# A change to a kernel

A Trainium2 kernel in raw Bass. Each change is traced through the code before it is run; then its result is given, and at the end why.

## The inputs

From the reference program:

~~~python
D_MODEL = 1024
BATCH = 1
SEQ = 1024
DEPTH = 1
CHUNK = 64
PLE_DIM = 256
EPS = 1e-6
LRU_WIDTH = D_MODEL // 2
LRU_BLOCKS = 8
LRU_BLOCK = LRU_WIDTH // LRU_BLOCKS
CONV_WIDTH = 4
LRU_C = 8.0
N_Q_HEADS = 8
N_KV_HEADS = 2
HEAD_DIM = 64
Q_GROUP = N_Q_HEADS // N_KV_HEADS
WINDOW = 128
WINDOW_CHUNKS = WINDOW // CHUNK
ATTN_WIDTH = N_Q_HEADS * HEAD_DIM
KV_WIDTH = N_KV_HEADS * HEAD_DIM
MIX_WIDTH = LRU_WIDTH + ATTN_WIDTH
IN_WIDTH = 2 * LRU_WIDTH + ATTN_WIDTH + 2 * KV_WIDTH
D_FF = 4 * D_MODEL
NEG_INF = -1e30
kernel_name = "hymba_rglru_swa_sink_alibi_block"
_drawn_inputs = setup_inputs
def setup_inputs(seed: int = 0) -> dict:
    key = jax.random.key(seed)
    ks = jax.random.split(key, 24)
    f32 = jnp.float32
    def nrm(k, shape, scale):
        return jax.random.normal(k, shape, f32) * scale
    def gain(k, shape):
        return 1.0 + 0.05 * jax.random.normal(k, shape, f32)
    a0 = jax.random.uniform(ks[10], (DEPTH, LRU_WIDTH), f32, 0.9, 0.999)
    base = a0 ** (1.0 / LRU_C)
    lam = jnp.log(base) - jnp.log1p(-base)
    return {
        "x": nrm(ks[0], (BATCH, SEQ, D_MODEL), 1.0),
        "p": nrm(ks[1], (DEPTH, BATCH, SEQ, PLE_DIM), 1.0),
        "g_mix": gain(ks[2], (DEPTH, D_MODEL)),
        "w_in": nrm(ks[3], (DEPTH, D_MODEL, IN_WIDTH), D_MODEL ** -0.5),
        "w_conv": nrm(ks[4], (DEPTH, CONV_WIDTH, LRU_WIDTH), CONV_WIDTH ** -0.5),
        "b_conv": nrm(ks[5], (DEPTH, LRU_WIDTH), 0.02),
        "w_lru_a": nrm(ks[6], (DEPTH, LRU_BLOCKS, LRU_BLOCK, LRU_BLOCK), LRU_BLOCK ** -0.5),
        "b_lru_a": nrm(ks[7], (DEPTH, LRU_WIDTH), 0.02),
        "w_lru_i": nrm(ks[8], (DEPTH, LRU_BLOCKS, LRU_BLOCK, LRU_BLOCK), LRU_BLOCK ** -0.5),
        "b_lru_i": nrm(ks[9], (DEPTH, LRU_WIDTH), 0.02),
        "lru_lambda": lam,
        "sinks": nrm(ks[11], (DEPTH, N_Q_HEADS), 0.5),
        "g_lru_out": gain(ks[12], (DEPTH, LRU_WIDTH)),
        "g_attn_out": gain(ks[13], (DEPTH, ATTN_WIDTH)),
        "w_out": nrm(ks[14], (DEPTH, MIX_WIDTH, D_MODEL), MIX_WIDTH ** -0.5),
        "g_ffn": gain(ks[15], (DEPTH, D_MODEL)),
        "w_ff1": nrm(ks[16], (DEPTH, D_MODEL, D_FF), D_MODEL ** -0.5),
        "w_ff2": nrm(ks[17], (DEPTH, D_FF, D_MODEL), D_FF ** -0.5),
        "g_ple": gain(ks[18], (DEPTH, D_MODEL)),
        "w_ple_gate": nrm(ks[19], (DEPTH, D_MODEL, D_MODEL), D_MODEL ** -0.5),
        "w_ple_proj": nrm(ks[20], (DEPTH, PLE_DIM, D_MODEL), PLE_DIM ** -0.5),
        "g_final": gain(ks[21], (D_MODEL,)),
    }
def setup_inputs(seed=0):
    import zlib
    import numpy as np
    out = dict(_drawn_inputs(seed))
    spreads = {}
    factors = {'b_lru_a': 21.369, 'b_lru_i': 8.0, 'g_ple': 25.929}
    for name, (base, spread) in spreads.items():
        noise = np.random.default_rng([zlib.crc32(name.encode()), seed]).standard_normal(out[name].shape)
        drawn = base * np.exp(spread * noise) if base else spread * noise
        out[name] = __import__('jax').numpy.asarray(drawn.astype(out[name].dtype))
    for name, factor in factors.items():
        out[name] = (out[name] * factor).astype(out[name].dtype)
    return out
~~~

## The kernel

This version passes the check below. Parts that the changes do not touch are left out, as marked.

~~~python
from contextlib import ExitStack
import numpy as np
import concourse.bass as bass
from concourse import mybir
F32 = mybir.dt.float32
F32R = mybir.dt.float32r
ALU = mybir.AluOpType
ACT = mybir.ActivationFunctionType
AX = mybir.AxisListType
P = 128
SEQ = 1024
D = 1024
KD = D // P
HALF = SEQ // 2
# ... lines 15 to 37 left out
PARTS = ((0, HALF), (HALF, HALF // 2), (HALF + HALF // 2, HALF // 2))
LAST = len(PARTS) - 1
# ... lines 40 to 57 left out
GATE_TOKENS = (PARTS[0], (HALF, HALF), PARTS[1], PARTS[2])
# ... lines 59 to 63 left out
POOL_OUT, DVE_OUT = (6, 7), range(6)
LAST_HALVES = PARTS[LAST][1] // P
# ... lines 66 to 76 left out
def build(nc, x, p, vectors, gates_w, w_in, w_out, w_ff1, w_ff2, w_ple_gate, w_ple_proj, alibi, out):
    ctx = ExitStack()
    with ctx:
# ... lines 80 to 85 left out
        XT, HH, HL, WH, WL, ST = 0, 32 * KB, 64 * KB, 96 * KB, 112 * KB, 128 * KB
        T, Y, G, Q = 144 * KB, 160 * KB, 176 * KB, 192 * KB
        KV = 208 * KB
        xT = at("xT", XT, [P, KD, SEQ])
# ... lines 90 to 136 left out
        r_fin = at("r_fin", KV, [P, SEQ])
# ... lines 138 to 145 left out
        for name, shape in (("r_mix", [P, SEQ]), ("ident", [P, P]), ("ones", [P, P]), ("vec", [P, NVEC]),
# ... lines 147 to 153 left out
        r_mix, ident, ones, vec = (small[n] for n in ("r_mix", "ident", "ones", "vec"))
# ... lines 155 to 158 left out
        (v_mix, v_conv, v_bconv, v_ba, v_bi, v_lam, v_lru, v_att, v_ffn, v_ple, v_fin, sink) = (
            vec[:, VEC[n]] for n in VEC)
        c_tanh, c_exp = lam[:, 4, :], lam[:, 5, :]
        bank = [ctx.enter_context(nc.psum_tensor(f"bank{i}", [P, HALF], F32)) for i in range(8)]
        x_in = [sem(f"x_in{i}") for i in range(8)]
        stage_in = [sem(f"stage_in{i}") for i in range(STAGES)]
        vec_in, gatew_in, bias_in, p_in = sem("vec_in"), sem("gatew_in"), sem("bias_in"), sem("p_in")
# ... lines 166 to 170 left out
        out_ready = [sem(f"out_ready{k}") for k in range(KD)]
# ... lines 172 to 199 left out
        fin_diagonal, fin_spread, fin_kept = (sem(n) for n in ("fin_diagonal", "fin_spread", "fin_kept"))
# ... lines 201 to 203 left out
        def half(hf):
            return slice(hf * HALF, (hf + 1) * HALF)
# ... lines 206 to 240 left out
        def main_bank(g):
            if g < L0:
                if g < 8:
                    return bank[g], None
                return bank[g % IN_BANKS], g - 8 if g < 12 else g - IN_BANKS
            if g < A0:
                i = (g - L0) % OUT_BANKS
                if g - L0 < OUT_BANKS:
                    return bank[i], max(q for q in range(L0) if q % IN_BANKS == i)
                return bank[i], g - OUT_BANKS
            i = A_BANKS[(g - A0) % 4]
            if g - A0 < 4:
                return bank[i], max(q for q in range(L0, A0) if (q - L0) % OUT_BANKS == i) if i < OUT_BANKS else None
            return bank[i], g - 4
        def in_group(g):
            if g < 8:
                return (g % 4) // 2, g // 4, g % 2
            return g // 4, (g % 4) // 2, g % 2
        def gate_block(i, n):
            m = n ^ i
            return slice(m * HD, (m + 1) * HD)
        def place(s):
            return (s % 2, s // 2) if s < 4 else (s // 2, s % 2)
        def piece_free(eng, n):
            if n < 2:
                eng.wait_ge(main_done, 6 + 2 * n)
            elif n < IN_PIECES:
                eng.wait_ge(main_done, 4 * (n + 1))
            elif n < IN_PIECES + 2:
                eng.wait_ge(main_done, L0 + 8 * (n - IN_PIECES + 1))
            else:
                eng.wait_ge(main_done, A0 + 12 + 4 * (n - IN_PIECES - 2))
        def tokens(part):
            return slice(PARTS[part][0], sum(PARTS[part]))
        def span(n):
            return (half(n % 2), HALF) if n < SS_FIN else (tokens(n - SS_FIN), PARTS[n - SS_FIN][1])
        def ring_tile(ring, q):
            return ring[:, q % RING, :] if q < SQ_BY[SS_FIN] else ring[:, q % RING, 0:PARTS[LAST][1]]
        def result(k, part):
            return xT[:, k, tokens(part)]
        def cell(q):
            m, t = CELLS[q]
# ... lines 283 to 292 stand in the diff
            first = tokens(LAST).start + c * P
            return r_fin[:, first:first + P]
        def cell_square(q):
            return sq2[:, (SQ_BY[SS_FIN - 1] + q) % RING, 0:cell(q)[3]]
        def add_square(eng, n, i, ring, total):
            q = SQ_BY[n] - SQ_TILES[n] + i
            if n >= 2 and i == 0:
                eng.wait_ge(ss_done, n - 1)
            eng.wait_ge(sq_done, q + 1)
            if q >= 1:
                eng.wait_ge(sq_used, q)
            dst, src = total[:, span(n)[0]], ring_tile(ring, q)
            if i == 0:
                eng.tensor_copy(dst, src).then_inc(sq_used, 1)
            else:
                eng.tensor_tensor(dst, dst, src, ALU.add).then_inc(sq_used, 1)
        block = ctx.enter_context(nc.Block())
        @block.sync
        def _(sp):
            def load_x(i):
                hf, k = i // 4, 2 * (i % 4)
                sp.dma_start(xT[:, k:k + 2, half(hf)], x.rearrange("(k p) t -> p k t", p=P)[:, k:k + 2, half(hf)]
                             ).then_inc(x_in[i], 16)
            def load_half(s, src):
                if s >= STAGES:
                    sp.wait_ge(w_split, s - STAGES + 1)
                sp.dma_start(stage[:, s % STAGES, :], src).then_inc(stage_in[s % STAGES], 16)
            def load_piece(n, w, i):
# ... lines 321 to 327 stand in the diff
                    x_in[1] if k == 2 else third_x_in, 16)
            for s in range(1, 4):
                if s > 1:
                    load_x(s)
                load_half(s, w_in[place(s)])
            for i in range(4, 8):
                load_x(i)
            for n in range(2, IN_PIECES):
                load_piece(n, w_in, n)
                if n == 2:
                    sp.dma_start(gate_w[:, :, :, :], gates_w).then_inc(gatew_in, 16)
            load_piece(IN_PIECES, w_out, 0)
            sp.wait_ge(y_normed, LT)
            sp.dma_start(bias[:, :], alibi).then_inc(bias_in, 16)
            for i in range(1, OUT_PIECES):
                load_piece(IN_PIECES + i, w_out, i)
            load_piece(FF_FIRST, w_ff1, 0)
            load_piece(FF_FIRST + 1, w_ff2, 0)
            def load_w1(b):
                for h in range(2):
                    sp.dma_start(w_raw[:, FF_FIRST % 2, h * HP:(h + 1) * HP], w_ff1[b, h]).then_inc(w1_in, 16)
            def load_w2(b):
                sp.wait_ge(ff2_done, 16 * b)
                for h in range(2):
                    sp.dma_start(w_raw[:, (FF_FIRST + 1) % 2, h * HP:(h + 1) * HP], w_ff2[b, h]).then_inc(w2_in, 16)
            sp.wait_ge(ff1_done, 4)
            load_w1(1)
            load_w2(1)
            with sp.Fori(2, FF_BLOCKS) as b:
                sp.wait_ge(prod_done, PRODUCTS * b - PRODUCTS)
                load_w1(b)
                load_w2(b)
            sp.wait_ge(prod_done, PRODUCTS * (FF_BLOCKS - 2) + 3)
            sp.dma_start(pT[:, :, :], p.rearrange("(k q) t -> q k t", q=P)).then_inc(p_in, 16)
            for h in range(2):
                sp.dma_start(pw_raw[:, h * HP:(h + 1) * HP], w_ple_proj[0, h]).then_inc(pw_in, 16)
            sp.wait_ge(prod_done, PRODUCTS * (FF_BLOCKS - 2) + 5)
            for i in range(GATE_PIECES):
                load_half(2 * (GATE_FIRST + i), w_ple_gate[i, 0])
                if i == 0:
                    sp.wait_ge(u_scaled, 4 * (FF_BLOCKS - 1))
                load_half(2 * (GATE_FIRST + i) + 1, w_ple_gate[i, 1])
            out_tiles = out.rearrange("(k p) t -> p k t", p=P)
            for part in range(LAST):
                for pair in range(KD // 2):
                    k = 2 * pair
                    sp.wait_ge(out_ready[k], part + 1)
                    sp.wait_ge(out_ready[k + 1], part + 1)
                    sp.dma_start(out_tiles[:, k:k + 2, tokens(part)], result(slice(k, k + 2), part)
                                 ).then_inc(out_done[pair], 16)
            for run in SP_STORES:
                for k in range(run.start, run.stop):
                    sp.wait_ge(out_ready[k], LAST + 1)
                sp.dma_start(out_tiles[:, run, tokens(LAST)], result(run, LAST)).then_inc(last_done, 16)
            for pair in range(KD // 2):
                sp.wait_ge(out_done[pair], 16 * LAST)
            sp.wait_ge(last_done, 16 * (len(SP_STORES) + len(ACT_STORES)))
        @block.gpsimd
        def _(pool):
            pool.memset(ident[:, :], 0.0).then_inc(pool_chain, 1)
            pool.memset(ones[:, :], 1.0).then_inc(consts, 1)
# ... lines 389 to 444 left out
            def w2_low(b):
                for h in range(2):
                    o = slice(h * HP, (h + 1) * HP)
                    pool.wait_ge(w2_high, 2 * b + (h - 1))
                    pool.tensor_tensor(w_lo[:, (FF_FIRST + 1) % 2, o], w_raw[:, (FF_FIRST + 1) % 2, o],
                                       w_hi[:, (FF_FIRST + 1) % 2, o], ALU.subtract).then_inc(w2_split, 1)
            pool.wait_ge(w_split, 2 * FF_FIRST + 3)
            low(2 * FF_FIRST + 3)
            pool.wait_ge(w_split, 2 * FF_FIRST + 4)
            pool.wait_ge(u_sq, RING_FREE + 3)
            pool.wait_ge(u_high, RING_FREE + 3)
            pool.tensor_tensor(u_lo[:, 0, half(1)], usq[:, 0, :], u_hi[:, 0, half(1)], ALU.subtract).then_inc(u_ready, 1)
            w1_low(1)
            pool.wait_ge(t_ready[3], LT)
            w2_low(1)
            w1_low(2)
            with pool.Fori(2, FF_BLOCKS - 1) as b:
                w2_low(b)
                w1_low(b + 1)
            w2_low(FF_BLOCKS - 1)
            sums(SS_PLE, sq2, acc2)
            low(2 * GATE_FIRST)
            low(2 * GATE_FIRST + 1)
            total_rest(pool, SS_PLE)
            low(2 * (GATE_FIRST + 1))
            low(2 * (GATE_FIRST + 1) + 1)
            sums(SS_PLE + 1, sq2, acc2)
            total_rest(pool, SS_PLE + 1)
            def final_add(q):
                m, t, tok, _ = cell(q)
                if m == 0:
                    pool.wait_ge(ss_done, SS_PLE + t + 1)
                pool.wait_ge(sq_done, SQ_BY[SS_FIN - 1] + q + 1)
                pool.wait_ge(sq_used, SQ_BY[SS_FIN - 1] + q)
                dst = acc2[:, tok]
                if m == 0:
                    pool.tensor_copy(dst, cell_square(q)).then_inc(sq_used, 1)
                else:
                    pool.tensor_tensor(dst, dst, cell_square(q), ALU.add).then_inc(sq_used, 1)
            for q in range(len(CELLS) - 2):
                final_add(q)
# ... lines 486 to 491 stand in the diff
        def _(pe):
            def passes(o, whi, wlo, hh, hl, first, last, onto=False):
                pe.matmul(o, whi, hh, start=first, stop=False, skip_group_check=onto)
                pe.matmul(o, whi, hl, start=False, stop=False, skip_group_check=onto)
                return pe.matmul(o, wlo, hh, start=False, stop=last, skip_group_check=onto)
            def group(g, n, kt, m, hf, k_h, h_first, ready, middle=None):
                cols = PIECE // kt
                o, before = main_bank(g)
                o = o[:, :]
                if before is not None:
                    pe.wait_ge(main_free, before + 1)
                for k in range(kt):
                    if ready and k == 0:
                        pe.wait_ge(w_split, 2 * n + 1)
                    if ready and k == kt // 2:
                        pe.wait_ge(w_split, 2 * n + 2)
                    if h_first is not None:
                        pe.wait_ge(h_ready, h_first + k + 1)
                    if middle is not None and k == kt // 2:
                        middle()
                    c = k * cols + m * P
                    sl = [w[:, n % 2, c:c + P] for w in (w_hi, w_lo)]
                    hh, hl = h_hi[:, k_h + k, half(hf)], h_lo[:, k_h + k, half(hf)]
                    last = passes(o, sl[0], sl[1], hh, hl, k == 0, k == kt - 1)
                last.then_inc(main_done, 1)
            def first_half():
                pe.wait_ge(first_high, 1)
                pe.wait_ge(h_high, H_MIX + 1)
                for m in range(2):
                    pe.matmul(bank[m][:, :], w_hi[:, 0, m * P:(m + 1) * P], h_hi[:, 0, half(0)], start=True,
                              stop=False)
                pe.wait_ge(first_low, 1)
                for m in range(2):
                    pe.matmul(bank[m][:, :], w_lo[:, 0, m * P:(m + 1) * P], h_hi[:, 0, half(0)], start=False,
                              stop=False)
                pe.wait_ge(h_ready, H_MIX + 1)
                for m in range(2):
                    pe.matmul(bank[m][:, :], w_hi[:, 0, m * P:(m + 1) * P], h_lo[:, 0, half(0)], start=False,
                              stop=False)
                for s in range(4):
                    n, h = place(s)
# ... lines 533 to 545 left out
            def sum_rows(n, total, b):
                if n >= 1:
                    pe.wait_ge(rms_done, n)
                tok, width = span(n)
                if n in SPLIT_SUMS:
# ... lines 551 to 553 left out
                    pe.matmul(bank[b][:, 0:width], ones_r[:, :], hi, start=True, stop=False)
                    pe.matmul(bank[b][:, 0:width], ones_r[:, :], lo, start=False, stop=True).then_inc(ss_done, 1)
                else:
                    pe.wait_ge(sq_used, SQ_BY[n])
                    pe.matmul(bank[b][:, 0:width], ones[:, :], total[:, tok], start=True, stop=True
# ... lines 559 to 628 left out
            for _ in range(WARM):
                pe.matmul(bank[7][:, 0:P], ones[:, :], ones[:, :], start=True, stop=True)
# ... lines 631 to 672 left out
            n1, n2 = FF_FIRST % 2, (FF_FIRST + 1) % 2
            def product(b, i):
                o = bank[(0, 1, 3, 2, 3, 0, 2)[i]][:, :]
                if i == 4:
                    pe.wait_ge(p5_read, b)
                if i == 5:
                    pe.wait_ge(p1_read, b)
                if i == 6:
                    pe.wait_ge(u3_made, b)
                pe.wait_ge(w1_split, PRODUCTS * b + (i + 1 - PRODUCTS))
                whi, wlo = left(i, w_hi, s_hi), left(i, w_lo, s_lo)
                hh, hl = right(i, h_hi, t_hi), right(i, h_lo, t_lo)
                for k in range(LT):
                    last = passes(o, whi[:, k, :], wlo[:, k, :], hh[:, k, :], hl[:, k, :], i < 4 and k == 0, k == LT - 1,
                                  i >= 4)
                last.then_inc(prod_done, 1)
            def ff2(b):
                for hf in range(2):
                    pe.wait_ge(u_ready, 4 * b + (2 * hf + 2 + RING_FREE))
                    for m in range(KD):
                        q = KD * hf + m
                        o = bank[4 + q % 4][:, :]
                        pe.wait_ge(y_added, 16 * b + (q + 1))
                        for k in range(2):
                            c = k * D + m * P
                            hh, hl = u_hi[:, k, half(hf)], u_lo[:, k, half(hf)]
                            last = passes(o, w_hi[:, n2, c:c + P], w_lo[:, n2, c:c + P], hh, hl, k == 0, k == 1)
                        last.then_inc(ff2_done, 1)
            pe.sem_inc(relu_done, 4)
            pe.sem_inc(y_added, 4)
            pe.wait_ge(rms_done, SS_ATT + 2)
            pe.wait_ge(w_split, 2 * (FF_FIRST + 1))
            for hf in range(2):
                for m in range(2):
                    pe.wait_ge(relu_done, 2 * hf + m + 1)
                pe.wait_ge(main_free, A0 + (14, 16)[hf])
                for k, m in [(k, m) for k in range(KD) for m in range(2)]:
                    if m == 0:
                        pe.wait_ge(ffn_ready, KD * hf + k + 1)
                    c = k * 256 + m * P
                    last = passes(bank[FIRST_FF[2 * hf + m]][:, :], w_hi[:, n1, c:c + P], w_lo[:, n1, c:c + P],
# ... lines 714 to 720 stand in the diff
            ff2(0)
            pe.wait_ge(relu_done, 4 + 4)
            for i in range(PRODUCTS):
                if i in (1, 2, 3, 6):
                    pe.wait_ge(t_ready[(0, 2, 1, 3, 0, 0, 4)[i]], LT)
                product(1, i)
            pe.wait_ge(w2_split, 2)
            ff2(1)
            with pe.Fori(2, FF_BLOCKS) as b:
                for i in range(PRODUCTS):
                    if i < 4:
                        pe.wait_ge((c11_read, u2_made, c12_made, c21_made)[i], b - 1)
                    product(b, i)
                pe.wait_ge(w2_split, 2 * b)
                ff2(b)
            pe.wait_ge(c11_read, FF_BLOCKS - 1)
            pe.wait_ge(u2_made, FF_BLOCKS - 1)
            pe.wait_ge(c12_made, FF_BLOCKS - 1)
            pe.wait_ge(c21_made, FF_BLOCKS - 1)
            def gate(q, middle=None):
                m, t, tok, width = cell(q)
                n = GATE_FIRST + m // 2
                if q >= 4:
                    pe.wait_ge(gate_scaled, q - 3)
                elif q < 2:
                    pe.wait_ge(pp_kept, 4 + q + 1)
                o = bank[GATE_BANKS[q % 4]][:, 0:width]
                for k in range(KD):
                    if m % 2 == 0 and k % 4 == 0:
                        pe.wait_ge(w_split, 2 * n + 1 + k // 4)
                    if m == 0:
                        pe.wait_ge(h_ready, H_PLE + KD * t + k + 1)
                    if middle is not None and k == 1:
                        middle()
                    c = k * 256 + (m % 2) * P
                    last = passes(o, w_hi[:, slot(n), c:c + P], w_lo[:, slot(n), c:c + P],
                                  h_hi[:, k, tok], h_lo[:, k, tok], k == 0, k == KD - 1)
                last.then_inc(gate_done, 1)
            def project(j, m, tok, width):
                if j == 0:
                    pe.wait_ge(pw_ready, 2)
# ... lines 762 to 765 left out
                    if j >= 4:
                        pe.wait_ge(pp_kept, j - 3)
                else:
                    o = bank[2 + j % 2]
                    if j < KD + 2:
                        pe.wait_ge(pp_kept, j - 1)
                    else:
                        pe.wait_ge(x_gated, 2 * CELLS.index(LATE_CELLS[j - KD - 2]) + 1)
                for k in range(2):
                    c = k * D + m * P
                    last = passes(o[:, 0:width], pw_hi[:, c:c + P], pw_lo[:, c:c + P],
                                  pT_hi[:, k, tok], pT_lo[:, k, tok], k == 0, k == 1)
                last.then_inc(ple_done, 1)
            for m in range(KD):
                project(m, m, half(0), HALF)
            pe.wait_ge(y_added, 4 + 16 * FF_BLOCKS)
            sum_rows(SS_PLE, acc2, 4)
            for q in range(0, len(CELLS), 2):
                gate(q)
                gate(q + 1, (lambda: sum_rows(SS_FIN + 1, acc2, 4)) if q == 16 else None)
                for i in (q, q + 1):
                    m, t, tok, width = cell(i)
                    if t > 0:
                        project(KD + LATE_CELLS.index(CELLS[i]), m, tok, width)
                if q == 2:
                    sum_rows(SS_PLE + 1, acc2, 4)
                if q == 12:
                    sum_rows(SS_FIN, acc2, 4)
            n = SS_FIN + LAST
            tok, width = span(n)
            pe.wait_ge(gate_scaled, len(CELLS) - 1)
            pe.wait_ge(sq_used, SQ_BY[n] - 2)
            pe.wait_ge(rms_done, n)
            def column_sums(c, src, first, last):
                return pe.matmul(bank[FIN_BANKS[c]][:, 0:1], src[:, c * P:(c + 1) * P], ones[:, 0:1], start=first, stop=last)
            for _ in range(WARM_END):
                pe.matmul(bank[5][:, 0:P], ones[:, :], ones[:, :], start=True, stop=True)
            for c in range(LAST_HALVES):
                column_sums(c, acc2[:, tok], True, False)
            pe.wait_ge(sq_done, SQ_BY[n] - 1)
            for c in range(LAST_HALVES):
                column_sums(c, ring_tile(sq2, SQ_BY[n] - 2), False, False)
# ... lines 808 to 817 stand in the diff
                n, h = place(s)
                act.wait_ge(stage_in[s % STAGES], stage_count(s))
                o = h * HP
                hi = w_hi[:, slot(n), o:o + HP]
                act.activation(hi, stage[:, s % STAGES, :], ACT.Copy).then_inc(w_high, 1)
            def stage_count(s):
                return 16 * (s // STAGES + 1)
            def split_high(i, src, scale, k, hf):
                dst = h_hi[:, k, half(hf)]
                if H_ATT <= i < H_PLE:
                    dst = by_chunk(dst)
                if scale is None:
                    act.activation(dst, src, ACT.Copy).then_inc(h_high, 1)
                else:
                    act.activation(dst, src, ACT.Copy, scale=scale).then_inc(h_high, 1)
            def square(q, ring, src):
                if q >= RING:
                    act.wait_ge(sq_used, q - RING + 1)
                act.activation(ring_tile(ring, q), src, ACT.Square).then_inc(sq_done, 1)
            def unit_square(u):
                act.wait_ge(o_read, u + 1)
                square(SQ_BY[SS_ATT - 1] + u, sq, qT[:, 2 * u:2 * u + 2, :, :].rearrange("p c j q -> p (c j q)"))
            def total_head(n):
                src, hi, _ = total_parts(n)
                act.wait_ge(sq_used, SQ_BY[n])
                act.activation(hi, src, ACT.Copy).then_inc(total_high, 1)
            def root(n, b, dst, width):
                act.wait_ge(ss_done, n + 1)
                tok, cols = span(n)
# ... lines 847 to 853 stand in the diff
            act.activation(w_hi[:, 0, 0:QP], stage[:, 0, 0:QP], ACT.Copy).then_inc(first_high, 1)
            act.wait_ge(vec_in, 16)
            act.wait_ge(first_x_in, 16)
            def mix_high(k, hf):
                if (k % 2 == 0) if hf or k > 1 else (k == 1):
                    act.wait_ge(x_in[4 * hf + k // 2], 16)
                if hf == 0 and k == 3:
                    act.wait_ge(third_x_in, 16)
                split_high(H_MIX + KD * hf + k, xT[:, k, half(hf)], v_mix[:, k:k + 1], k, hf)
            def mix_square(k, hf):
                square(KD * hf + k, sq, xT[:, k, half(hf)])
            mix_high(0, 0)
            mix_high(1, 0)
            act.wait_ge(stage_in[0], 16)
            act.activation(w_hi[:, 0, QP:HP], stage[:, 0, QP:HP], ACT.Copy).then_inc(w_high, 1)
            mix_high(2, 0)
            mix_square(0, 0)
            mix_high(3, 0)
            high(1)
            for k in range(1, 4):
                mix_square(k, 0)
            mix_high(4, 0)
            high(2)
            mix_high(5, 0)
            mix_square(4, 0)
            mix_high(6, 0)
            mix_square(5, 0)
            mix_high(7, 0)
            high(3)
            mix_square(6, 0)
            mix_square(7, 0)
            for k in range(KD):
                mix_high(k, 1)
                mix_square(k, 1)
                if k == 1:
                    act.activation(ones_r[:, :], ones[:, :], ACT.Copy).then_inc(ones_ready, 1)
                    total_head(SS_MIX)
            root(SS_MIX, 7, r_mix, D)
            total_head(SS_MIX + 1)
            root(SS_MIX + 1, 7, r_mix, D)
            act.wait_ge(lam_abs, 1)
# ... lines 895 to 914 left out
            for g in range(IN_GROUPS):
# ... lines 916 to 938 left out
                if 22 <= g < 26:
# ... lines 940 to 943 left out
                    act.activation(v[:, c:c + 4, :], bank[6 + i % 2][:, :].rearrange("p (c d) -> p c d", d=P), ACT.Copy
# ... lines 945 to 964 left out
            for u in range(UNITS):
# ... lines 966 to 968 left out
                act.activation(probT[:, 0:512], bank[6][:, :], ACT.Copy).then_inc(pt0_read, 1)
                if u == 0:
                    lru_high(1)
                if u == UNITS - 1:
                    act.wait_ge(pt_done, 2 * UNITS)
                    act.activation(probT[:, 512:1024], bank[7][:, :], ACT.Copy).then_inc(pt1_read, 1)
# ... lines 975 to 999 left out
            def ffn_split(k, hf):
# ... lines 1001 to 1003 left out
                act.activation(h_hi[:, k, half(hf)], xT[:, k, half(hf)], ACT.Copy, scale=v_ffn[:, k:k + 1]
                               ).then_inc(ffn_high, 1)
            def ffn_scale(k, hf):
# ... lines 1007 to 1009 left out
                act.activation(raw_h(k, hf), xT[:, k, half(hf)], ACT.Copy, scale=v_ffn[:, k:k + 1]
                               ).then_inc(ffn_scaled, 1)
            def ffn_square(k, hf):
                act.wait_ge(main_free, A0 + 8 * hf + k + 1)
                square(SQ_BY[SS_FFN + hf] - 8 + k, sq, xT[:, k, half(hf)])
# ... lines 1015 to 1055 left out
            def t_high_part(i):
                for k in range(LT):
# ... lines 1058 to 1060 left out
                    act.activation(t_hi[i][:, k, :], t_raw[i][:, k, :], ACT.Copy).then_inc(t_high[i], 1)
            def w1_high_part(b, i):
# ... lines 1063 to 1066 left out
                act.activation(left(i, w_hi, s_hi), left(i, w_raw, s_raw), ACT.Copy).then_inc(w1_high, 1)
# ... lines 1068 to 1071 left out
            def embedding_high():
                act.wait_ge(p_in, 16)
                for i in range(4):
                    act.activation(pT_hi[:, i % 2, half(i // 2)], pT[:, i % 2, half(i // 2)], ACT.Copy
                                   ).then_inc(pp_high, 1)
                act.wait_ge(pw_in, 32)
                for h in range(2):
                    o = slice(h * HP, (h + 1) * HP)
                    act.activation(pw_hi[:, o], pw_raw[:, o], ACT.Copy).then_inc(pw_high, 1)
            def ff_block(b, last=False):
# ... lines 1082 to 1084 left out
                act.activation(relu[:, 0, :], bank[0][:, :], ACT.Copy).then_inc(p1_read, 1)
                act.wait_ge(w2_in, 32 * b)
                for h in range(2):
                    o = slice(h * HP, (h + 1) * HP)
                    act.activation(w_hi[:, (FF_FIRST + 1) % 2, o], w_raw[:, (FF_FIRST + 1) % 2, o], ACT.Copy
                                   ).then_inc(w2_high, 1)
                act.wait_ge(prod_done, done + 3)
                act.activation(relu[:, 1, :], bank[3][:, :], ACT.Copy).then_inc(p5_read, 1)
# ... lines 1093 to 1095 left out
                act.activation(late[:, 0, :], bank[0][:, :], ACT.Copy).then_inc(c11_read, 1)
# ... lines 1097 to 1117 left out
            def ple_high(k, hf):
                act.wait_ge(y_added, 4 + 16 * (FF_BLOCKS - 1) + KD * hf + k + 1)
                split_high(H_PLE + KD * hf + k, xT[:, k, half(hf)], v_ple[:, k:k + 1], k, hf)
                square(SQ_BY[SS_PLE + hf] - 8 + k, sq2, xT[:, k, half(hf)])
            def keep(m):
                act.wait_ge(ple_done, m + 1)
                act.activation(kept[:, m, :], bank[m % 4][:, :], ACT.Copy).then_inc(pp_kept, 1)
# ... lines 1125 to 1138 left out
            root(SS_PLE, 4, r_mix, D)
            for k in range(6, KD):
                ple_high(k, 1)
            def sigmoid(q):
                act.wait_ge(gate_scaled, q + 1)
                g = gt[:, q % 2, 0:cell(q)[3]]
                act.activation(g, g, ACT.Sigmoid).then_inc(gate_sig, 1)
            def final_square(q):
                m, _, tok, _ = cell(q)
                act.wait_ge(x_gated, 2 * (q + 1))
                act.wait_ge(sq_used, SQ_BY[SS_FIN - 1] + q - 1)
                act.activation(cell_square(q), xT[:, m, tok], ACT.Square).then_inc(sq_done, 1)
            def final_scale(k):
                if k < KD - 1:
                    act.wait_ge(sq_done, SQ_BY[SS_FIN - 1] + CELLS.index((k, 1 if k < 4 else 3)) + 1)
                else:
                    act.wait_ge(last_square, 1)
                x_k = xT[:, k, tokens(LAST)]
                act.activation(scaled(k), x_k, ACT.Copy, scale=v_fin[:, k:k + 1]).then_inc(x_scaled, 1)
            for q in range(len(CELLS)):
                if q in (14, 17):
                    root(SS_FIN + (q == 17), 4, r_fin, D)
                sigmoid(q)
                if q == 0:
                    total_head(SS_PLE + 1)
                if q == 3:
                    root(SS_PLE + 1, 4, r_mix, D)
                if q in (5, 7):
                    act.wait_ge(gate_done, q + 1)
                    gate_high(GATE_FIRST + 2 + (q == 7))
                if q == len(CELLS) - 1:
                    act.activation(lam[:, 2, :], ones[:, 0:LT], ACT.Sqrt)
                    final_square(q - 1)
                    final_scale(KD - 2)
                elif q % 2 == 1:
                    final_square(q - 1)
                    final_square(q)
                if 16 <= q < 19:
                    for k in (2 * (q - 16), 2 * (q - 16) + 1):
                        final_scale(k)
            for c in range(LAST_HALVES):
                act.wait_ge(ss_done, SS_FIN + LAST + c + 1)
# ... lines 1181 to 1186 stand in the diff
                act.dma_start(out.rearrange("(k p) t -> p k t", p=P)[:, run, tokens(LAST)], result(run, LAST)
                              ).then_inc(last_done, 16)
        @block.vector
        def _(dve):
            chained = [0]
            def link(ins):
                chained[0] += 1
                ins.then_inc(dve_chain, 1)
                dve.wait_ge(dve_chain, chained[0])
            def split_low(i, src, scale, k, hf):
                dve.wait_ge(h_high, i + 1)
                o, hi = h_lo[:, k, half(hf)], h_hi[:, k, half(hf)]
                if H_ATT <= i < H_PLE:
                    o, hi = by_chunk(o), by_chunk(hi)
                if scale is None:
                    dve.tensor_tensor(o, src, hi, ALU.subtract).then_inc(h_ready, 1)
                else:
                    dve.scalar_tensor_tensor(out=o, in0=src, scalar=scale, in1=hi, op0=ALU.mult,
                                             op1=ALU.subtract).then_inc(h_ready, 1)
            def w_low(s):
                n, h = place(s)
                o = h * HP
                dve.wait_ge(w_split, s)
                dve.wait_ge(w_high, s + 1)
                dve.tensor_tensor(w_lo[:, slot(n), o:o + HP], stage[:, s % STAGES, :], w_hi[:, slot(n), o:o + HP],
                                  ALU.subtract).then_inc(w_split, 1)
            def invert(n, dst):
                dve.wait_ge(rms_done, n + 1)
                link(dve.reciprocal(dst[:, span(n)[0]], dst[:, span(n)[0]]))
            def evac(g):
                n, hf, m = in_group(g)
                dve.wait_ge(main_done, g + 1)
                if n < 2:
                    dst = lx(2 * n + m)[:, half(hf)]
                elif n < 4:
                    dst = gl[:, 2 * (n - 2) + m, half(hf)]
                elif n == 4:
                    dst = (kT, vT)[m][:, PAD + hf * HALF:PAD + (hf + 1) * HALF]
                else:
                    dst = q_tile(2 * (n - 5) + m, hf)
                src, r = main_bank(g)[0][:, :], r_mix[:, half(hf)]
                if n >= 5:
# ... lines 1229 to 1281 left out
            dve.wait_ge(vec_in, 16)
            def mix_low(k, hf):
                split_low(H_MIX + KD * hf + k, xT[:, k, half(hf)], v_mix[:, k:k + 1], k, hf)
# ... lines 1285 to 1369 left out
            def add_l(g):
                n, hf, m = g // 8, (g % 8) // 4, g % 4
                dve.wait_ge(main_done, L0 + g + 1)
                dst = xT[:, 4 * n + m, half(hf)]
# ... lines 1374 to 1458 left out
            def add_a(g):
                hf, k = g // 8, g % 8
                dve.wait_ge(main_done, A0 + g + 1)
                dst = xT[:, k, half(hf)]
                dve.tensor_tensor(dst, main_bank(A0 + g)[0][:, :], dst, ALU.add).then_inc(main_free, 1)
            def ffn_low(k, hf):
                dve.wait_ge(ffn_high, KD * hf + k + 1)
                dve.scalar_tensor_tensor(out=h_lo[:, k, half(hf)], in0=xT[:, k, half(hf)], scalar=v_ffn[:, k:k + 1],
# ... lines 1467 to 1570 left out
            def add_ff(b, q):
                hf, m = q // KD, q % KD
                dve.wait_ge(ff2_done, 16 * b + (q + 1))
                dst = xT[:, m, half(hf)]
# ... lines 1575 to 1609 left out
            for q in range(16):
# ... lines 1611 to 1620 left out
                elif q >= KD:
                    k = q - KD
                    split_low(H_PLE + k, xT[:, k, half(0)], v_ple[:, k:k + 1], k, 0)
            for i in range(6):
                split_low(H_PLE + KD + i, xT[:, i, half(1)], v_ple[:, i:i + 1], i, 1)
            invert(SS_PLE, r_mix)
            def gate_scale(q):
                _, _, tok, width = cell(q)
# ... lines 1629 to 1631 left out
                dve.tensor_tensor(gt[:, q % 2, 0:width], bank[GATE_BANKS[q % 4]][:, 0:width], r_mix[:, tok], ALU.mult
                                  ).then_inc(gate_scaled, 1)
            def gate_add(q):
                m, t, tok, width = cell(q)
                g, x_q = gt[:, q % 2, 0:width], xT[:, m, tok]
# ... lines 1637 to 1640 left out
                else:
                    j = KD + LATE_CELLS.index(CELLS[q])
                    dve.wait_ge(ple_done, j + 1)
                    projected = bank[2 + j % 2][:, 0:width]
# ... lines 1645 to 1647 left out
            def out_tile(k, part):
                dve.scalar_tensor_tensor(out=result(k, part), in0=xT[:, k, tokens(part)], scalar=v_fin[:, k:k + 1],
                                         in1=r_fin[:, tokens(part)], op0=ALU.mult, op1=ALU.mult
                                         ).then_inc(out_ready[k], 1)
            for q in range(0, len(CELLS), 2):
                gate_scale(q)
                if q == 0:
                    for i in range(6, KD):
                        split_low(H_PLE + KD + i, xT[:, i, half(1)], v_ple[:, i:i + 1], i, 1)
                if q == 14:
                    invert(SS_FIN, r_fin)
                if q == 16:
                    for k in (2, 3, 4):
                        out_tile(k, 0)
                if q == 18:
                    for k in (6, 7):
                        out_tile(k, 0)
                    for k in (0, 1):
                        out_tile(k, 1)
                gate_scale(q + 1)
                if q == 16:
                    invert(SS_FIN + 1, r_fin)
                gate_add(q)
                gate_add(q + 1)
                if q == 2:
                    invert(SS_PLE + 1, r_mix)
                if q in (4, 6):
                    for h in range(2):
                        w_low(2 * (GATE_FIRST + 2 + (q == 6)) + h)
                if q == 14:
                    for k in (0, 1):
                        out_tile(k, 0)
                if q == 16:
                    out_tile(5, 0)
            q = len(CELLS) - 1
            x_last = xT[:, cell(q)[0], cell(q)[2]]
            dve.wait_ge(x_gated, 2 * (q + 1))
            dve.wait_ge(sq_used, SQ_BY[SS_FIN - 1] + q - 1)
            dve.tensor_tensor(cell_square(q), x_last, x_last, ALU.mult).then_inc(last_square, 1)
            for k in range(2, KD - 2):
                out_tile(k, 1)
            dve.wait_ge(rms_done, SS_FIN + LAST + LAST_HALVES)
            columns = lam[:, 3, 0:LAST_HALVES]
            dve.reciprocal(columns, columns).then_inc(fin_ready, 1)
            dve.wait_ge(fin_ready, 1)
            for c in range(LAST_HALVES):
                dve.tensor_scalar(fin_diag(c), ident[:, :], fin_column(c), None, ALU.mult).then_inc(fin_diagonal, 1)
# ... lines 1695 to 1703 stand in the diff
                                  ).then_inc(out_ready[k], 1)
def kernel(**inputs):
    import concourse.bacc as bacc
    from concourse.bass_utils import run_bass_kernel_spmd
    f = {n: np.asarray(a) for n, a in inputs.items()}
    def pieces(w, kt):
        rows, cols = w.shape
        c = PIECE // kt
        w = w.reshape(rows // (kt * P), 2, kt // 2, P, cols // c, c)
        return np.ascontiguousarray(w.transpose(0, 4, 1, 3, 2, 5).reshape(-1, 2, P, HP))
    heads = np.arange(ATT).reshape(NKV, NQ // NKV, HD).transpose(1, 0, 2).ravel()
    w_in = f["w_in"][0]
    o2, o3 = 2 * LRU, 2 * LRU + ATT
    w_in = np.concatenate([w_in[:, :o2], w_in[:, o3:], w_in[:, o2:o3][:, heads]], axis=1)
    w_out = np.concatenate([f["w_out"][0][:LRU], f["w_out"][0][LRU:][heads]], axis=0)
    gates_w = np.zeros((P, 2, LT, P), np.float32)
    for i, n in enumerate(("w_lru_a", "w_lru_i")):
        for j in range(LT):
            for b in range(2):
                gates_w[b * HD:(b + 1) * HD, i, j, b * HD:(b + 1) * HD] = f[n][0, 2 * j + b]
    sinks = f["sinks"][0].reshape(NKV, 1, 2, 2).repeat(2, axis=1).transpose(3, 0, 1, 2).reshape(2, 1, 8).repeat(
        HD, axis=1).reshape(P, 8)
    columns = {n: f[n].reshape(-1, P).T for n in VEC if n != "sinks"}
    columns["g_attn_out"] = f["g_attn_out"][0][heads].reshape(-1, P).T
    columns["sinks"] = sinks
    arrays = {
        "x": np.ascontiguousarray(f["x"][0].T),
        "p": np.ascontiguousarray(f["p"][0, 0].T),
        "vectors": np.ascontiguousarray(np.concatenate([columns[n] for n in VEC], axis=1)),
        "gates_w": gates_w,
        "w_in": pieces(w_in, KD),
        "w_out": pieces(w_out, LT),
        "w_ff1": pieces(f["w_ff1"][0], KD),
        "w_ff2": pieces(f["w_ff2"][0], 2),
        "w_ple_gate": pieces(f["w_ple_gate"][0], KD),
        "w_ple_proj": pieces(f["w_ple_proj"][0], 2),
    }
    head = (4 * np.arange(2)[None, :, None] + 2 * np.arange(2)[None, None, :]
            + np.repeat(np.arange(2), HD)[:, None, None])
    dist = np.abs(CHUNK + np.tile(np.arange(CHUNK), 2)[:, None] - np.arange(2 * CHUNK)[None, :])
    arrays["alibi"] = (-(2.0 ** -(head + 1.0))[:, :, :, None] * dist[:, None, None, :]).reshape(P, 512).astype(
# ... lines 1745 to 1752 left out
~~~

## The check

Each version is built for the chip and then run in the instruction-level simulator with its race detector on. The run must end, and the outputs must be finite and agree with the reference within bounds. A version can fail by a data race, a semaphore race, a deadlock, NaN or inf, wrong values, a read of memory that it has not written, or a refusal by the build. The simulator fills memory that was never written with NaN and refuses most reads of bytes that still belong to an earlier tile.

## Change 1, to the kernel above

~~~diff
--- before.py
+++ after.py
@@ -283,10 +283,7 @@
             first, width = GATE_TOKENS[t]
             return m, t, slice(first, first + width), width
         def scaled(k):
-            width = PARTS[LAST][1]
-            if k in POOL_OUT:
-                return xT[:, k, tokens(LAST)]
-            return bank[(7, 0, 1)[k // 2]][:, k % 2 * width:(k % 2 + 1) * width]
+            return xT[:, k, tokens(LAST)]
         def fin_column(c):
             return lam[:, 3, c:c + 1]
         def fin_diag(c):
@@ -321,7 +318,7 @@
                 for h in range(2):
                     load_half(2 * n + h, w[i, h])
             sp.dma_start(stage[:, 0, 0:QP], w_in[0, 0, :, 0:QP]).then_inc(first_w_in, 16)
-            sp.dma_start(xT[:, 1, half(0)], x[P:2 * P, half(0)]).then_inc(x_in[0], 16)
+            sp.dma_start(vec[:, :], vectors).then_inc(vec_in, 16)
             sp.dma_start(stage[:, 0, QP:HP], w_in[0, 0, :, QP:HP]).then_inc(stage_in[0], 16)
             for k in (2, 3):
                 sp.dma_start(xT[:, k, half(0)], x[k * P:(k + 1) * P, half(0)]).then_inc(
@@ -486,6 +483,7 @@
             pool.wait_ge(x_scaled, KD)
             pool.wait_ge(fin_kept, 1)
             for k in POOL_OUT:
+                pool.wait_ge(out_ready[k], LAST)
                 pool.tensor_tensor(result(k, LAST), xT[:, k, tokens(LAST)], r_fin[:, tokens(LAST)], ALU.mult
                                    ).then_inc(out_ready[k], 1)
         @block.tensor
@@ -714,7 +712,7 @@
                                   h_hi[:, k, half(hf)], h_lo[:, k, half(hf)], k == 0, k == KD - 1)
                     if k == KD - 1:
                         last.then_inc(ff1_done, 1)
-                    if hf == 0 and m == 1 and k == 6:
+                    if hf == 1 and m == 1 and k == 0:
                         sum_rows(SS_FFN + 1, acc, 7)
             pe.wait_ge(rms_done, SS_FFN + 2)
             pe.wait_ge(w_split, 2 * (FF_FIRST + 2))
@@ -808,10 +806,11 @@
             pe.wait_ge(last_square, 1)
             for c in range(LAST_HALVES):
                 column_sums(c, ring_tile(sq2, SQ_BY[n] - 1), False, True).then_inc(ss_done, 1)
-            for c in range(LAST_HALVES):
-                pe.wait_ge(fin_diagonal, c + 1)
-                pe.matmul(bank[6][:, c * P:(c + 1) * P], ones[:, :], fin_diag(c), start=True, stop=True
-                          ).then_inc(fin_spread, 1)
+            for b in (6, 7):
+                for c in range(LAST_HALVES):
+                    pe.wait_ge(fin_diagonal, c + 1)
+                    pe.matmul(bank[b][:, c * P:(c + 1) * P], ones[:, :], fin_diag(c), start=True, stop=True
+                              ).then_inc(fin_spread, 1)
         @block.scalar
         def _(act):
             def high(s):
@@ -847,7 +846,7 @@
                 act.activation(dst[:, tok], bank[b][:, 0:cols], ACT.Sqrt, bias=eps[:, 0:1],
                                scale=1.0 / width).then_inc(rms_done, 1)
             act.dma_start(xT[:, 0, half(0)], x[0:P, half(0)]).then_inc(first_x_in, 16)
-            act.dma_start(vec[:, :], vectors).then_inc(vec_in, 16)
+            act.dma_start(xT[:, 1, half(0)], x[P:2 * P, half(0)]).then_inc(x_in[0], 16)
             act.wait_ge(consts, 3)
             act.activation(lam[:, 2, :], ones[:, 0:LT], ACT.Square)
             act.wait_ge(first_w_in, 16)
@@ -1181,6 +1180,8 @@
                 act.activation(fin_column(c), bank[FIN_BANKS[c]][:, 0:1], ACT.Sqrt, bias=eps[:, 0:1], scale=1.0 / D
                                ).then_inc(rms_done, 1)
             final_scale(KD - 1)
+            act.wait_ge(fin_spread, 2 * LAST_HALVES)
+            act.activation(r_fin[:, tokens(LAST)], bank[7][:, 0:PARTS[LAST][1]], ACT.Copy).then_inc(fin_kept, 1)
             for run in ACT_STORES:
                 for k in range(run.start, run.stop):
                     act.wait_ge(out_ready[k], LAST + 1)
@@ -1695,9 +1696,7 @@
             for k in range(KD - 2, KD):
                 out_tile(k, 1)
             dve.wait_ge(fin_spread, LAST_HALVES)
-            r_last = r_fin[:, tokens(LAST)]
-            dve.tensor_copy(r_last, bank[6][:, 0:PARTS[LAST][1]]).then_inc(fin_kept, 1)
-            dve.wait_ge(fin_kept, 1)
+            r_last = bank[6][:, 0:PARTS[LAST][1]]
             dve.wait_ge(x_scaled, KD - 2)
             for k in DVE_OUT:
                 dve.tensor_tensor(result(k, LAST), scaled(k), r_last, ALU.mult
~~~

### Trace

1. Hunks in order.
   - `scaled(k)` becomes `xT[:, k, 768:1024]` for every k. Banks 7, 0 and 1 no longer hold scaled tiles.
   - SP now loads `vec` (`vec_in`). The ACT hunk loads `xT[:, 1, half(0)]` (`x_in[0]`).
   - Pool adds `wait_ge(out_ready[k], LAST)` for k = 6, 7.
   - `sum_rows(SS_FFN + 1, acc, 7)` moves from (hf 0, m 1, k 6) to (hf 1, m 1, k 0).
   - PE spreads the diagonal into banks 6 and 7, so `fin_spread` reaches 4.
   - ACT waits for `fin_spread` 4, copies bank 7 into `r_fin[:, 768:1024]` and raises `fin_kept`.
   - DVE drops its copy and the `fin_kept` wait. `r_last` is bank 6, columns 0:256.

2. Constants. PARTS = (0,512), (512,256), (768,256), so LAST = 2 and LAST_HALVES = 256/128 = 2. GATE_TOKENS t=1 covers 512:1024 and t=3 covers 768:1024.

3. In-place scaling. Does `final_scale(0)` overwrite x before its square is read? It waits `sq_done` past `CELLS.index((0, 1))`, whose square reads `xT[:, 0, 512:1024]`. For k = 4, 5 and 6 the wait names cell (k, 3), columns 768:1024. For k = 7 it waits `last_square`, which DVE raises on its own read. `final_square` had waited `x_gated` 2(q+1), so the residual writes have landed. The waits kept from the bank version cover the in-place write.

4. Other readers of these columns. `out_tile(k, 1)` and the stores of part 1 touch 512:768; part 0 touches 0:512. Neither meets 768:1024. `split_high` and `split_low` for PLE read xT before the gate matmuls that need `h_ready`, hence before gating. No remaining reader of the unscaled values appears.

5. DVE multiply. `tensor_tensor(result(k, LAST), scaled(k), r_last, ALU.mult)` runs for k = 0..5. `x_scaled` KD-2 = 6 is reached after k = 0..5, since ACT scales in that order and 6, 7 come later. The inputs are one SBUF tile and one PSUM tile; the Trainium skill's PSUM page allows VectorE at most one tensor input from PSUM, and this has one. Output equals input 0 exactly, at the same addresses, so there is no partial overlap. The value is x·g_final·r, as before.

6. Spread counts. PE order is bank 6 c=0, bank 6 c=1, bank 7 c=0, bank 7 c=1, with increments 1, 2, 3, 4. Matmuls complete in program order, so DVE's `fin_spread` 2 means both halves of bank 6 are written. While DVE reads bank 6, PE writes only bank 7: different banks. The second `start=True` in a bank clears bits, not data, so columns 0:128 stay.

7. `fin_diag(c)` lies in `r_fin[:, 768+128c ...]`, the bytes ACT overwrites. Can ACT overwrite the diagonal while PE reads it for bank 7? ACT waits for 4, after the last matmul has completed. DVE's diagonal writes reach ACT through `fin_diagonal`, PE and `fin_spread`. DVE no longer writes there. Both orders hold.

8. Bank 7 before the spread. Might a gate output or column sum still live there? `GATE_BANKS` and `FIN_BANKS` are left out. Every gate read by DVE precedes `last_square` on data (`x_gated` 40), and PE waited for `last_square`. The column sums were read by ACT before `rms_done`, which DVE awaits before making the diagonals. Any earlier use is therefore ordered, whatever the tuples hold. ACT's copy of bank 7 follows `fin_spread` 4, when no PE write remains.

9. Removed DVE chain. Formerly DVE raised `fin_kept` after `out_tile(6, 1)` and `out_tile(7, 1)`. ACT's increment carries no such order: those tiles are issued after `fin_diagonal`, so `fin_spread` 4 may come first. Could Pool's increment of `out_ready[6]` meet SP's wait for 2? Pool now waits for `out_ready[k]` 2, made of DVE's parts 0 and 1, before its own third increment. That line closes the semaphore race. Pool's `fin_kept` wait also covers its read of `r_fin[:, 768:1024]`, and `x_scaled` 8 covers its xT read.

10. Cycle at the end? ACT raises `rms_done` for both columns, then scales k = 7, then waits `fin_spread` 4. PE needs only `fin_diagonal` 2. DVE needs `rms_done`, then `fin_spread` 2 and `x_scaled` 6. None of these depends on ACT's copy. Pool follows ACT, and ACT's stores come after its own copy. The chain runs forward.

11. Swapped loads. `x_in[0]` still gets 16; `mix_high(1, 0)` waits for it because k == 1 satisfies the condition at hf 0. `mix_square(1, 0)` follows on ACT, and `split_low` waits `h_high`. `vec_in` gets 16; ACT and DVE wait for it before `v_mix`. Each DMA has its own semaphore, so queue order is not relied on.

12. Moved sum, bank. Does it destroy an open FF group? The printed loop formerly ran hf 1's matmuls after the bank 7 sum without waiting for its root; `rms_done, SS_FFN + 2` comes only after the loop. Had `FIRST_FF[2]` or `[3]` been 7, those writes would have had nothing ordering them against ACT's read; had `[0]` or `[1]` been 7, the old sum would have broken an open group. As that version passes, bank 7 is outside all four. `last` is not altered by the call, and `ff1_done` is raised only at k = 7.

13. Moved sum, liveness. PE now needs `main_free` A0+16 and `ffn_ready` 9 before issuing it. `main_free` comes from `add_a`, which the second-half squares needed already. Could `ffn_ready` 9 sit behind `root(SS_FFN + 1)` on ACT or its `invert` on DVE? That would be a cycle. The calls are in left-out lines 1015 to 1055 and the omitted DVE lines. The printed `ffn_split` and `ffn_low` operate on xT and `v_ffn` with no r operand, so the data need no such order. The queue order stays unseen.

14. Weighing. The riskiest new access is ACT's write over the diagonals, closed by `act.wait_ge(fin_spread, 2 * LAST_HALVES)`; the lost ordering of `out_ready` is closed by Pool's new wait. The only remaining exposure is a hang at the moved sum if unseen queue order opposes it. No printed line shows a fault, so a pass is forecast.

Verdict before the run: it passes the check (chance of passing: 85 in 100).

### Result

The version passed the check. It also gave the right result on a Trainium2 chip.

## Why change 1 passed

A near version failed with a semaphore race:

~~~text
SemaphoreRace: Pool (I-619) increments semaphore 133:out_ready6 from 2 to 3 and is not ordered after SP (I-262)'s wait for it >= 2, which can be met by DVE (I-5922) (incremented it to 2) and also by this update: on hardware the wait may pass after either.
~~~

From that version to this one:

~~~diff
--- before.py
+++ after.py
@@ -484,4 +484,5 @@
             pool.wait_ge(fin_kept, 1)
             for k in POOL_OUT:
+                pool.wait_ge(out_ready[k], LAST)
                 pool.tensor_tensor(result(k, LAST), xT[:, k, tokens(LAST)], r_fin[:, tokens(LAST)], ALU.mult
                                    ).then_inc(out_ready[k], 1)
~~~

The change most easily breaks at `out_ready[6]` and `out_ready[7]`. DVE makes the first two increments, SP waits for `part + 1`, at most 2, before storing part 1, and Pool makes the third.

Before the change, DVE issued `out_tile(k, 1)` for both tiles and only then its `tensor_copy` with `fin_kept`. Pool's `pool.wait_ge(fin_kept, 1)` therefore also placed Pool behind DVE's second increment.

The change moves `fin_kept` to ACT, which waits only for `fin_spread` and its own scaling. DVE issues those two tiles after the diagonals, so ACT may raise `fin_kept` while they are pending.

The near version lacks `pool.wait_ge(out_ready[k], LAST)`. Its message names this: Pool's increment of `out_ready6` "from 2 to 3" is not ordered after SP's wait for 2, which DVE's or Pool's update can meet. SP could then store `result(slice(k, k + 2), 1)` before DVE wrote it (not run).

With the added wait, Pool increments only once the value is 2, which DVE alone can produce. The rule comes from the message: a wait must not be reachable by alternative unordered increments. The copy over the diagonals is separately held by `act.wait_ge(fin_spread, 2 * LAST_HALVES)`.

The trace in hindsight. The forecast was right. Step 9 decided it: it saw that ACT's `fin_kept` does not carry DVE's order and closed the semaphore race with Pool's wait for 2, the one line the near version lacks. Steps 8, 12 and 13 touched left-out lines: step 8 argued for any bank tuple, step 12 inferred that bank 7 is outside `FIRST_FF` from the earlier version passing, and step 13 left the unseen queue order around `ffn_ready` 9 open. The pass settles that doubt about a hang at the moved `sum_rows(SS_FFN + 1, acc, 7)`.

To carry over. When the increment that releases an engine moves to another engine, check which earlier increments of a shared counter the old one also ordered. If another engine waits for 2, a third increment must be ordered after that wait or after the first two increments, for example by its own wait for 2 or by another chain such as the old `fin_kept`.
